# A change to a kernel

A Trainium2 kernel in raw Bass. Each change is traced through the code before it is run; then its result is given, and at the end why.

## The inputs

From the reference program:

~~~python
D_MODEL = 1024
BATCH = 1
SEQ = 256
DEPTH = 2
CHUNK = 64
N_MIXERS = 4
Q_BLOCK = 128
EPS = 1e-6
GMLP_CHUNK = 128
GMLP_WIDTH = 1024
GMLP_GROUPS = 8
GMLP_GROUP_DIM = GMLP_WIDTH // GMLP_GROUPS
DIFF_HEADS = 8
DIFF_HEAD_DIM = 64
DIFF_V_DIM = 2 * DIFF_HEAD_DIM
FOX_HEADS = 16
FOX_HEAD_DIM = 64
RNN_WIDTH = 1280
RNN_BLOCKS = 16
RNN_BLOCK_DIM = RNN_WIDTH // RNN_BLOCKS
RNN_CONV = 4
RGLRU_C = 8.0
D_FF = 2816
FFN_CONV = 3
REL_BUCKETS = 32
REL_MAX_DIST = 128
N_A = (DEPTH - 0 + N_MIXERS - 1) // N_MIXERS
N_B = (DEPTH - 1 + N_MIXERS - 1) // N_MIXERS
N_C = (DEPTH - 2 + N_MIXERS - 1) // N_MIXERS
N_D = (DEPTH - 3 + N_MIXERS - 1) // N_MIXERS
DEPTH_2 = 1
D_MIX = D_MODEL
MLA_HEADS = 8
MLA_NOPE = 64
MLA_ROPE = 32
MLA_V = 64
MLA_Q_RANK = 384
MLA_KV_RANK = 256
ROPE_BASE = 10000.0
MOBA_HEADS = 8
MOBA_HEAD_DIM = 64
MOBA_BLOCK = 256
MOBA_TOPK = 3
FFN_RES = 0.5
NEG_INF = -1e30
D_IN = sum(IN_SPLITS)
D_CAT = MLA_HEADS * MLA_V + MOBA_HEADS * MOBA_HEAD_DIM
def setup_inputs(seed=0):
    out = dict(first_inputs(seed))
    for name, value in second_inputs(seed + 1).items():
        if name != "x":
            out[name + "_2"] = value
    return out
def setup_inputs(seed=0):
    import zlib
    import numpy as np
    out = dict(_drawn_inputs(seed))
    spreads = {}
    factors = {'ffn_conv_b': 4.255,
     'ffn1_norm_2': 8.0,
     'mix_norm_2': 8.0,
     'mla_q_norm_2': 8.0,
     'mla_kv_norm_2': 8.0,
     'ffn2_norm_2': 23.134,
     'final_norm_2': 7.412}
    for name, (base, spread) in spreads.items():
        noise = np.random.default_rng([zlib.crc32(name.encode()), seed]).standard_normal(out[name].shape)
        drawn = base * np.exp(spread * noise) if base else spread * noise
        out[name] = __import__('jax').numpy.asarray(drawn.astype(out[name].dtype))
    for name, factor in factors.items():
        out[name] = (out[name] * factor).astype(out[name].dtype)
    return out
~~~

## The kernel

This version passes the check below. Parts that the changes do not touch are left out, as marked.

~~~python
import math
from contextlib import ExitStack
import concourse.bass as bass
from concourse import mybir
F32 = mybir.dt.float32
F32R = mybir.dt.float32r
I32 = mybir.dt.int32
ALU = mybir.AluOpType
ACT = mybir.ActivationFunctionType
AX_X = mybir.AxisListType.X
P = 128
T = 256
TT = T // P
D = 1024
KT = D // P
FF = 2816
NF = FF // P
W = 1024
RING = 6
EPS = 1e-6
# ... lines 21 to 27 stand in the diff
LAMBDA_INIT = 0.8 - 0.6 * math.exp(-0.3 * 1)
REL = 384
# ... lines 30 to 32 left out
DIFF = FFN0 + 3 * NF
FFN1 = DIFF + 4 * KT
FFN2 = FFN1 + 3 * NF
MIX = FFN2 + 3 * NF
# ... lines 37 to 49 left out
K_ID, K_PERM, K_MASK, K_INV = 0, P, 2 * P, 2 * P + SC
N_CST = K_INV + 1
PRE_G = [C_NORM, C_NORM + 2 * KT, C_NORM + 4 * KT, C_NORM + 6 * KT,
# ... lines 53 to 61 left out
def build_program(nc, io):
    with ExitStack() as ctx:
        def sb(name, shape, dt=F32):
            return ctx.enter_context(nc.sbuf_tensor(name, shape, dt))
        def ps(name, shape):
            return ctx.enter_context(nc.psum_tensor(name, shape, F32))
        def sem(name):
            return ctx.enter_context(nc.semaphore(name))
# ... lines 70 to 75 left out
        AH = sb("a_high", [P, KT, T], F32R)
        AL = sb("a_low", [P, KT, T], F32R)
        c4h = sb("c4_high", [P, T], F32R)
        c4l = sb("c4_low", [P, T], F32R)
        sq = sb("sq", [P, KT, T])
        big1 = sb("big1", [P, 2048])
        big2 = sb("big2", [P, 2048])
        big3 = sb("big3", [P, 2048])
        wa = sb("wa", [P, 2, 2, SC])
        wb = sb("wb", [P, 2, 2, SC])
        wc = sb("wc", [P, 2, 2, SC])
        qk = sb("qk", [P, 2, 2, T])
# ... lines 88 to 94 stand in the diff
        ones = sb("ones", [P, P])
        rbc = sb("rbc", [P, T])
        rt = sb("rt", [P, TT])
        diag = sb("diag", [P, 4, P])
# ... lines 99 to 105 stand in the diff
        lnr = sb("lnr", [P, TT])
        nm, sm, rs = (sb(n, [P, 2, 4]) for n in ("nm", "sm", "rs"))
        lamc = sb("lamc", [P, 2])
        ss = sb("ss", [P, TT, HEADS])
        ssd = sb("ssd", [P, TT, HEADS])
        ssr = sb("ssr", [P, TT, HEADS])
        lamrow = sb("lamrow", [P, 4, DIFF_D])
        lams = sb("lams", [P, 4])
        subg = sb("subg", [P, 1])
# ... lines 115 to 117 left out
        G = ps("G", [P, 2, 512])
        Y = ps("Y", [P, KT, T])
        Z = ps("Z", [P, 512])
        PB = ps("PB", [P, 512])
        Yb = Y[:].rearrange("p (b j) t -> p b (j t)", b=4)
        ident = cst[:, K_ID:K_ID + P]
        vg = big1[:].rearrange("p (t c) -> p t c", t=TT)
        u8 = big2[:].rearrange("p (k t) -> p k t", k=KT)
        wsT = big3[:, 0:D]
        off = big3[:, D:2 * D].rearrange("p (g t) -> p g t", g=KT)
        bsrow = wc[:].rearrange("p a b c -> p (a b c)")[:, 0:D]
        otok = big2[:].rearrange("p (t e d) -> p t e d", t=TT, e=HEADS)
        mobaV = big1[:, 0:1024].rearrange("p (t c) -> p t c", t=TT)
        mlaV = big1[:, 1024:2048].rearrange("p (t c) -> p t c", t=TT)
        qT = big2[:].rearrange("p (e t) -> p e t", e=HEADS)
        kT = big3[:].rearrange("p (e t) -> p e t", e=HEADS)
# ... lines 134 to 142 stand in the diff
        CH = [AH[:, k, :] for k in range(4)] + [c4h[:]]
        CL = [AL[:, k, :] for k in range(4)] + [c4l[:]]
        ld = [sem(f"landed{s}") for s in range(RING)]
        hi = sem("high_split")
        lo = sem("low_split")
        used = sem("panels_used")
        x_in = [sem(f"x_in{k}") for k in range(4)]
        par_in, cst_in, ws_in, rel_in, pos_in, lam_in, out_sem = (
            sem(n) for n in ("par_in", "cst_in", "ws_in", "rel_in", "pos_in", "lam_in", "out_stored"))
        consts = sem("consts_set")
        ws_masked, rowsum_r, off_r = sem("ws_masked"), sem("rowsum_r"), sem("off_r")
        relt_ps, relt_r, rel_wr, rel_rd, bias_r = (
            sem(n) for n in ("relt_ps", "relt_r", "rel_written", "rel_read", "bias_r"))
        pos_r, ang_r, sin_r, tab_r, dist_r = (sem(n) for n in ("pos_r", "ang_r", "sin_r", "tables_r", "dist_r"))
# ... lines 157 to 162 left out
        xr, cv0, cva, cv, ac_r, pr, hh, hl = (
            sem(n) for n in ("ffn_in", "tap2", "tap1", "conv_r", "gated", "product", "hid_high", "hid_low"))
        vg_r, mv_s, lnsd_r, vhat_r, ug_r, u_r, m_r, vp_r, s_r = (
            sem(n) for n in ("vg_r", "mean_var", "lnsd_r", "vhat_r", "ug_r", "u_r", "mixed_r", "vp_r", "s_r"))
        ah, al = sem("a_high_r"), sem("a_low_r")
        v_r, qk_r, sc_r, nm_r, ex_r, at_r, T_r, pt_r, pv_r, ov_r, ss_r, ot_r = (
            sem(n) for n in ("v_r", "qk_r", "scores_r", "negmax_r", "exp_r", "attn_r", "turned", "turned_r",
                             "pv_r", "ov_r", "ss_r", "out_turned"))
# ... lines 171 to 178 stand in the diff
        scratch_ap = scratch.ap()
        block = ctx.enter_context(nc.Block())
        def linker(eng, s):
            n = [0]
            def link(ins):
                n[0] += 1
# ... lines 185 to 191 stand in the diff
        @block.sync
        def _(sp):
            panels = io["panels"]
            def load(n, j):
                sp.dma_start(raw[:, j, :], panels[n]).then_inc(ld[j], 16)
# ... lines 197 to 204 stand in the diff
                    sp.wait_ge(lo, i * RING + (j + 1 - RING))
                    load(i * RING + j, j)
            for n in range(turns * RING, PANELS):
                sp.wait_ge(lo, n + 1 - RING)
# ... lines 209 to 214 left out
        def _(pool):
            link = linker(pool, pc)
# ... lines 217 to 241 left out
            for bits in (6, 15, 24, None):
                part = rest if bits is None else math.floor(rest * 2.0 ** bits) / 2.0 ** bits
# ... lines 244 to 247 left out
            for q, c0, n in ((0, 0, P), (1, P, T)):
# ... lines 249 to 253 left out
                link(g.tensor_scalar(tmp[:, 0:n], d, 0.0, 2.0, ALU.max, ALU.mult))
                link(g.tensor_tensor(d, tmp[:, 0:n], d, ALU.subtract))
            g.tensor_tensor(dist[:], dist[:], cst[:, K_MASK:K_MASK + SC], ALU.subtract).then_inc(dist_r, 1)
# ... lines 257 to 264 stand in the diff
                    g.tensor_tensor(h[:, j, :], h[:, j, :], u8[:, j, :], ALU.add).then_inc(h_r, 1)
            for b in POST:
# ... lines 267 to 279 stand in the diff
            def split(n, j, turn):
                act.wait_ge(ld[j], turn * 16 + 16)
                s.copy(WH[:, j, :], raw[:, j, :]).then_inc(hi, 1)
            def splits(first, last):
                for n in range(first, last + 1):
                    if n >= RING:
                        act.wait_ge(used, n - RING + 1)
                    split(n, n % RING, n // RING)
            loads = [-1]
            def preload(func):
                loads[0] += 1
                s.activation(junk[:, loads[0]:loads[0] + 1], eps[:], func)
            def stat(b, post):
                k = stat_at(b, post)
                act.wait_ge(st_ms, k + 1)
                s.activation(rbc[:], PB[:, 0:T], ACT.Sqrt, bias=eps[:], scale=1.0 / D).then_inc(st_std, 1)
# ... lines 296 to 374 left out
            def exps(a):
                b = a % 2
                act.wait_ge(nm_r, a + 1)
                if a >= 2:
                    act.wait_ge(at_r, a - 1)
                for m in range(2):
                    s.activation(wb[:, b, m, 0:P], wa[:, b, m, 0:P], ACT.Exp, bias=nm[:, b, m:m + 1],
                                 accum_out=sm[:, b, m:m + 1])
                    last = s.activation(wb[:, b, m, P:SC], wa[:, b, m, P:SC], ACT.Exp, bias=nm[:, b, 2 + m:3 + m],
                                        accum_out=sm[:, b, 2 + m:3 + m])
                last.then_inc(ex_r, 1)
            def turned_out(a, m):
                act.wait_ge(T_r, seen_turns(a, m) + 1)
# ... lines 388 to 395 stand in the diff
                          io["lam"].to_broadcast([P, 4 * DIFF_D])).then_inc(lam_in, 16)
# ... lines 397 to 402 left out
            act.wait_ge(used, 2 * 4)
            for t in range(TT):
                for c in range(2):
                    s.activation(vg[:, t, c * 512:(c + 1) * 512], Yb[:, 2 * c + t, :],
                                 ACT.Gelu_apprx_tanh, scale=rt[:, t:t + 1]).then_inc(vg_r, 1)
            splits(12, 13)
# ... lines 409 to 426 stand in the diff
            preload(ACT.Exp)
            s.activation(lams[:, 2:4], lams[:, 0:2], ACT.Exp).then_inc(lam_e, 1)
# ... lines 429 to 432 left out
            act.wait_ge(used, DIFF + 8)
            for c in range(2):
# ... lines 435 to 460 stand in the diff
            ffn(2, FFN2, False)
# ... lines 462 to 479 left out
            act.wait_ge(used, B + 10)
            for t in range(TT):
                s.activation(mobaV[:, t, :], Yb[:, t, :], ACT.Copy, scale=rt[:, t:t + 1]).then_inc(v_r, 1)
            splits(B + 15, B + 18)
# ... lines 484 to 525 stand in the diff
            ffn(3, FFN3, False)
            boundary(7)
        @block.vector
        def _(dve):
            v = nc.vector
            link = linker(dve, dv)
            def split(j):
                v.tensor_tensor(WL[:, j, :], raw[:, j, :], WH[:, j, :].bitcast(F32), ALU.subtract).then_inc(lo, 1)
            def splits(first, last):
                for n in range(first, last + 1):
                    dve.wait_ge(hi, n + 1)
                    split(n % RING)
            def stat(b, post):
                k = stat_at(b, post)
                dve.wait_ge(st_std, k + 1)
                v.reciprocal(rbc[:], rbc[:]).then_inc(st_bc, 1)
                dve.wait_ge(st_bc, k + 1)
# ... lines 543 to 585 left out
            def spread(ap, n):
                return ap.unsqueeze(1).to_broadcast([ap.shape[0], n, ap.shape[1]])
# ... lines 588 to 641 left out
            def evac_qk(a, n_used, scale):
                g = a % 2 if a < HEADS else (a - 7) % 2
                dve.wait_ge(used, n_used)
                v.scalar_tensor_tensor(out=qk[:, a % 2, 0, :], in0=G[:, g, 0:T], scalar=scale, in1=rbc[:],
                                       op0=ALU.mult, op1=ALU.mult)
                v.tensor_tensor(qk[:, a % 2, 1, :], G[:, g, T:2 * T], rbc[:], ALU.mult).then_inc(qk_r, 1)
# ... lines 648 to 654 stand in the diff
                elif a < 12:
# ... lines 656 to 664 left out
            def weigh(a):
# ... lines 666 to 715 left out
            def u_pair(k):
                dve.wait_ge(used, 10 + 2 * k)
                if k >= 2:
# ... lines 719 to 728 stand in the diff
                    out=sq[:, k, :].rearrange("p (n t) -> p n t", n=2),
                    in0=Y[:, k, :].rearrange("p (n t) -> p n t", n=2),
# ... lines 731 to 754 stand in the diff
            v.tensor_scalar(subg[:], par[:, C_SUB:C_SUB + 1], 1.0 - LAMBDA_INIT, None, ALU.mult)
            ffn(0, FFN0, True)
            dve.wait_ge(lam_e, 1)
            v.scalar_tensor_tensor(out=lams[:, 0:1], in0=lams[:, 3:4], scalar=-LAMBDA_INIT, in1=lams[:, 2:3],
                                   op0=ALU.add, op1=ALU.subtract).then_inc(lam_r, 1)
# ... lines 760 to 797 stand in the diff
            ffn(2, FFN2, False)
# ... lines 799 to 801 left out
            for k in range(3):
                dve.wait_ge(used, B + 2 * k + 2)
# ... lines 804 to 819 left out
            for t in range(4):
                last = v.tensor_scalar(diag[:, t, :], ident, rtc[:, t:t + 1], None, ALU.mult)
            last.then_inc(cdiag, 1)
# ... lines 823 to 835 stand in the diff
            evac_qk(8, B + 12, DIFF_D ** -0.5)
# ... lines 837 to 842 left out
            def outs(a):
# ... lines 844 to 850 left out
                last.then_inc(ov_r, 1)
            def low_out(a):
# ... lines 853 to 870 stand in the diff
                                G[0:64, (11 + u) % 2, :].rearrange("p (m t) -> p m t", m=2),
                                spread(rkv[0:64, :], 2), ALU.mult).then_inc(mk_r, 1)
# ... lines 873 to 876 left out
            weigh(9)
# ... lines 878 to 920 stand in the diff
            ffn(3, FFN3, False)
            boundary(7)
        @block.tensor
        def _(pe):
            mm = nc.tensor.matmul
            def ready(n):
                pe.wait_ge(hi, n + 1)
                pe.wait_ge(lo, n + 1)
            def product(out, j, c, w, xh, xl, first, last, skip=False):
                mm(out, WH[:, j, c:c + w], xh, start=first, stop=False, skip_group_check=skip)
                mm(out, WH[:, j, c:c + w], xl, start=False, stop=False, skip_group_check=skip)
                return mm(out, WL[:, j, c:c + w], xh, start=False, stop=last, skip_group_check=skip)
            def tile_out(n, j, out):
                ready(n)
                for k in range(KT):
                    last = product(out, j, k * P, P, XH[:, k, :], XL[:, k, :], k == 0, k == KT - 1)
                last.then_inc(used, 1)
# ... lines 938 to 943 left out
            def stat(b):
                pe.wait_ge(h_acc, b + 1)
                add_up(0, True, True)
# ... lines 947 to 961 left out
            def rows_step(n, k0, outs, b=None):
                ready(n)
                j = n % RING
                for k2 in range(2):
# ... lines 966 to 969 left out
                    for t in range(TT):
                        xh, xl = XH[:, k, t * P:(t + 1) * P], XL[:, k, t * P:(t + 1) * P]
                        mm(outs[t], xh, hic, start=k == 0, stop=False)
# ... lines 973 to 986 stand in the diff
                    end = product(Y[:, k, :], j, k * P, P, xh, xl, first and k % 2 == 0, last, skip=True)
                    if last and k in (1, 3, 5):
                        end.then_inc(y_bank, 1)
                end.then_inc(used, 1)
# ... lines 991 to 1025 left out
            def scores(a):
                b = a % 2
                if a < 12:
                    pe.wait_ge(qk_r, a + 1)
                for m in range(2):
                    if a < 12:
# ... lines 1032 to 1039 stand in the diff
            def turn(a, m):
                if a < HEADS:
                    pe.wait_ge(at_r, a + 1)
                else:
                    pe.wait_ge(ex_r, a + 1)
                if seen_turns(a, m):
                    pe.wait_ge(pt_r, seen_turns(a, m))
                if a >= 10 and m == 0:
                    pe.wait_ge(al, HEADS + (12 if a == 12 else a - 1))
                src = wc[:, a % 2, 0, :] if a < HEADS else wb[:, a % 2, m, :]
                for c in range(3):
                    last = nc.tensor.transpose(PB[:, c * P:(c + 1) * P], src[:, c * P:(c + 1) * P], ident)
                last.then_inc(T_r, 1)
            def weigh_values(a, m):
# ... lines 1054 to 1064 left out
                if a < HEADS or m == 1:
                    last.then_inc(pv_r, 1)
            pe.wait_ge(consts, 1)
            pe.wait_ge(rel_in, 16)
            mm(Z[0:HEADS, 0:REL], relw[:, 0:HEADS], relw[:, HEADS:HEADS + REL], start=True, stop=True)\
# ... lines 1070 to 1080 stand in the diff
                if k >= 4 and k % 2 == 0:
                    pe.wait_ge(ug_r, k // 2 - 1)
# ... lines 1083 to 1093 left out
            for k in range(KT):
                pe.wait_ge(al, k + 1)
                n = GMLP + 16 + k
                rows_into_y(n, n % RING, AH[:, k, :], AL[:, k, :], k == 0, k == KT - 1)
            post(1)
            ffn(0, FFN0, 1)
# ... lines 1100 to 1138 stand in the diff
            ffn(2, FFN2, 4)
            B = MIX
# ... lines 1141 to 1166 left out
            def moba_pair(j):
                if j == 0:
                    pe.wait_ge(cu_r, 3)
                elif j == 1:
                    pe.wait_ge(kr_r, 1)
                elif j >= 2:
                    pe.wait_ge(qk_r, HEADS + j - 1)
                for m in range(2):
                    n = B + 10 + 2 * j + m
                    tile_out(n, n % RING, G[:, (j + 1) % 2, m * T:(m + 1) * T])
# ... lines 1177 to 1207 stand in the diff
                if u % 2 == 0:
                    ready(n)
# ... lines 1210 to 1215 left out
            def mla_v():
# ... lines 1217 to 1228 left out
            def pair_out(a):
                pe.wait_ge(ov_r, a + 1)
                if a in (11, 15):
                    pe.wait_ge(al, HEADS + a)
                else:
                    pe.wait_ge(pt_r, seen_turns(a + 1, 1) + 1)
                for t in range(TT):
                    last = nc.tensor.transpose(PB[:, t * P:(t + 1) * P], otk[:, a % 2, t, :], ident)
                last.then_inc(ot_r, 1)
# ... lines 1238 to 1244 left out
            scores(8)
            moba_pair(2)
# ... lines 1247 to 1261 stand in the diff
                    pe.wait_ge(nm_r, a + 1)
                    scores(a + 1)
# ... lines 1264 to 1290 left out
def _mix_panels(w_in, w_uq, w_ukv, w_out):
    import numpy as np
    c = _feature_panels(w_in[:, 0:Q_RANK + KV_RANK])
    kr = _feature_panels(np.tile(w_in[:, 640:672], (1, 4)))
# ... lines 1295 to 1305 stand in the diff
    return np.concatenate([c, kr, mv, pairs, uq, uk, uv, rows[4:], rows[:4]])
def _cols(v):
# ... lines 1308 to 1315 left out
def _consts():
    import numpy as np
    c = np.zeros((P, N_CST), np.float32)
    c[:, K_ID:K_ID + P] = np.eye(P)
# ... lines 1320 to 1331 stand in the diff
    import concourse.bacc as _bacc
    from concourse.bass_utils import run_bass_kernel_spmd as _run
# ... lines 1334 to 1367 left out
    io = {k[3:]: nc.dram_tensor(k, v.shape, mybir.dt.from_np(v.dtype), kind="ExternalInput").ap()
          for k, v in arrays.items()}
# ... lines 1370 to 1374 left out
~~~

## The check

Each version is built for the chip and then run in the instruction-level simulator with its race detector on. The run must end, and the outputs must be finite and agree with the reference within bounds. A version can fail by a data race, a semaphore race, a deadlock, NaN or inf, wrong values, a read of memory that it has not written, or a refusal by the build. The simulator fills memory that was never written with NaN and refuses most reads of bytes that still belong to an earlier tile.

## Change 1, to the kernel above

~~~diff
--- before.py
+++ after.py
@@ -21,7 +21,7 @@
 NEG = -1.0e30
 HEADS = 8
 DIFF_D = 64
-QD = 96
+QD, RD = 96, 32
 ROT = 64
 Q_RANK, KV_RANK = 384, 256
 SC = P + T
@@ -88,7 +88,7 @@
         otk = sb("otk", [P, 2, TT, P])
         bias = sb("bias", [P, HEADS, SC])
         dist = sb("dist", [P, SC])
-        cosk, sink, cosq, sinq = (sb(n, [P, T]) for n in ("cosk", "sink", "cosq", "sinq"))
+        cosk, sink, facq = (sb(n, [P, T]) for n in ("cosk", "sink", "facq"))
         krt, rot = sb("krt", [P, T]), sb("rot", [P, T])
         par = sb("par", [P, N_PAR])
         cst = sb("cst", [P, N_CST])
@@ -99,7 +99,7 @@
         rtc = sb("rtc", [P, 4])
         stdc = sb("stdc", [P, 4])
         eps = sb("eps", [P, 1])
-        junk = sb("junk", [P, 24])
+        junk = sb("junk", [P, 32])
         lnst = sb("lnst", [P, TT, 2, 6])
         lnmv = sb("lnmv", [P, TT, 2])
         lnsd = sb("lnsd", [P, TT])
@@ -134,9 +134,7 @@
         craw = wa[:].rearrange("p a b c -> p (a b c)")[:, 0:5 * T].rearrange("p (k t) -> p k t", k=5)
         csq = wb[:].rearrange("p a b c -> p (a b c)")[:, 0:5 * T].rearrange("p (k t) -> p k t", k=5)
         sqb = sq[:].rearrange("p (b j) t -> p b (j t)", b=4)
-        qrot = sq[:, 0:2, :].rearrange("p e t -> p (e t)")
-        qraw = sq[:, 2:4, :].rearrange("p e t -> p (e t)")
-        CR, SR, rkv = sq[:, 4, :], sq[:, 5, :], sq[:, 6, :]
+        CR, rkv = sq[:, 4, :], sq[:, 6, :]
         relw = otk[:].rearrange("p a b c -> p (a b c)")[0:32, 0:HEADS + REL]
         lamp = otk[:, 1, :, 0:DIFF_D]
         relt = qk[:].rearrange("p a b c -> p (a b c)")[0:HEADS, 0:REL]
@@ -171,8 +169,7 @@
         ssd_r, on_r = sem("ssd_r"), sem("on_r")
         cu_r, csq_r, cms, cstd, cdiag, cbc, ch_r, cl_r, kr_ps, kr_r = (
             sem(n) for n in ("cu_r", "csq_r", "cms", "cstd", "cdiag", "cbc", "ch_r", "cl_r", "kr_ps", "kr_r"))
-        kt_rot, qu_ps, qraw_r, qt_r, qp_r, q2_r, mq_r, mk_r, mlav_r = (
-            sem(n) for n in ("kt_rot", "qu_ps", "qraw_r", "qt_r", "qp_r", "q2_r", "mq_r", "mk_r", "mlav_r"))
+        kt_rot, qu_ps, qt_r, mk_r, mlav_r = (sem(n) for n in ("kt_rot", "qu_ps", "qt_r", "mk_r", "mlav_r"))
         ku_ps = sem("ku_ps")
         dv, pc, ac = sem("vector_chain"), sem("pool_chain"), sem("scalar_chain")
         scratch = nc.dram_tensor("rel_rows", [HEADS, P * REL], F32)
@@ -185,7 +182,7 @@
                 ins.then_inc(s, 1)
                 eng.wait_ge(s, n[0])
             return link
-        Q_DONE = [(qu_ps, 1), (qu_ps, 2), (used, MIX + 20), (used, MIX + 21)]
+        Q_DONE = [(qu_ps, 1), (qu_ps, 2), (qu_ps, 3), (used, MIX + 21)]
         K_DONE = [(ku_ps, 1), (used, MIX + 22), (ku_ps, 2), (used, MIX + 23)]
         def seen_turns(a, m):
             return a if a < HEADS else HEADS + 2 * (a - HEADS) + m
@@ -197,8 +194,11 @@
             sp.dma_start(par[:], io["params"]).then_inc(par_in, 16)
             for k in range(4):
                 sp.dma_start(h[:, 2 * k:2 * k + 2, :], io["x"][:, 2 * k:2 * k + 2, :]).then_inc(x_in[k], 16)
-            for n in range(RING):
-                load(n, n)
+                if k < 3:
+                    load(2 * k, 2 * k)
+                    load(2 * k + 1, 2 * k + 1)
+            sp.dma_start(wsT, io["w_s"]).then_inc(ws_in, 16)
+            sp.dma_start(bsrow, io["b_s"].to_broadcast([P, D])).then_inc(ws_in, 16)
             turns = PANELS // RING
             with sp.Fori(1, turns) as i:
                 for j in range(RING):
@@ -257,8 +257,9 @@
             pool.wait_ge(sin_r, 1)
             link(g.tensor_tensor(cosk[:], cosk[:], cosk[:], ALU.mult))
             link(g.tensor_scalar(cosk[:], cosk[:], -2.0, 1.0, ALU.mult, ALU.add))
-            g.tensor_scalar(cosq[:], cosk[:], QD ** -0.5, None, ALU.mult)
-            g.tensor_scalar(sinq[:], sink[:], QD ** -0.5, None, ALU.mult).then_inc(tab_r, 1)
+            link(g.tensor_scalar(facq[0:QD, :], cosk[0:QD, :], QD ** -0.5, None, ALU.mult))
+            g.tensor_scalar(facq[QD:P, :], sink[QD:P, :], QD ** -0.5, None, ALU.mult).then_inc(tab_r, 1)
+            pool.wait_ge(tab_r, 1)
             def add_branch(b):
                 for j in range(KT):
                     pool.wait_ge(t_r, KT * (b - 1) + j + 1)
@@ -267,13 +268,8 @@
                 add_branch(b)
             pool.wait_ge(h_r, KT * len(POST))
             pool.wait_ge(kr_r, 1)
-            g.tensor_copy(kT[ROT:QD, :, :], krt[ROT:QD, :].unsqueeze(1).to_broadcast([QD - ROT, HEADS, T]))\
+            g.tensor_copy(kT[ROT:P, :, :], krt[ROT:P, :].unsqueeze(1).to_broadcast([P - ROT, HEADS, T]))\
                 .then_inc(kt_rot, 1)
-            for u in range(4):
-                pool.wait_ge(q2_r, u + 1)
-                dst = qT[ROT:QD, 2 * u:2 * u + 2, :]
-                g.tensor_tensor(dst, dst, qrot[ROT:QD, :].rearrange("p (e t) -> p e t", e=2), ALU.add)\
-                    .then_inc(mq_r, 1)
         @block.scalar
         def _(act):
             s = nc.scalar
@@ -388,8 +384,6 @@
                 s.copy(wc[:, a % 2, 1 if a < HEADS else m, :], PB[:, 0:SC]).then_inc(pt_r, 1)
             act.dma_start(relw, io["rel"]).then_inc(rel_in, 16)
             act.dma_start(cst[:], io["consts"]).then_inc(cst_in, 16)
-            act.dma_start(wsT, io["w_s"]).then_inc(ws_in, 16)
-            act.dma_start(bsrow, io["b_s"].to_broadcast([P, D])).then_inc(ws_in, 16)
             act.dma_start(posi[:, 0:T], io["pos_row"].to_broadcast([P, T])).then_inc(pos_in, 16)
             act.dma_start(posi[:, T:T + TT], io["pos_col"]).then_inc(pos_in, 16)
             act.dma_start(lamrow[:].rearrange("p a b -> p (a b)"),
@@ -409,18 +403,28 @@
             act.wait_ge(mv_s, 1)
             s.activation(lnsd[:], lnmv[:, :, 1], ACT.Sqrt, bias=eps[:]).then_inc(lnsd_r, 1)
             preload(ACT.Gelu_apprx_tanh)
-            for k in range(4):
+            def gate_u(k):
                 act.wait_ge(ug_r, k + 1)
                 s.activation(u8[:, 2 * k:2 * k + 2, :], wa[:, k % 2, :, 0:T], ACT.Gelu_apprx_tanh).then_inc(u_r, 1)
-                splits(14 + 2 * k, 15 + 2 * k)
+            def high_s(k):
+                act.wait_ge(s_r, k + 1)
+                s.copy(AH[:, k, :], sq[:, k, :]).then_inc(ah, 1)
+            gate_u(0)
+            splits(14, 15)
+            gate_u(1)
+            splits(16, 17)
+            for k in range(4):
+                high_s(k)
+            gate_u(2)
+            splits(18, 19)
+            high_s(4), high_s(5)
+            gate_u(3)
+            high_s(6), high_s(7)
+            splits(20, 22)
             act.wait_ge(ang_r, 1)
             s.activation(sink[:], posf[:, 0, 0:T], ACT.Sin)
             s.activation(cosk[:], posf[:, 0, 0:T], ACT.Sin, scale=0.5).then_inc(sin_r, 1)
-            for k in range(KT):
-                act.wait_ge(s_r, k + 1)
-                s.copy(AH[:, k, :], sq[:, k, :]).then_inc(ah, 1)
-                if k >= 1:
-                    splits(21 + k, 21 + k)
+            splits(23, 28)
             boundary(1)
             ffn(0, FFN0, True)
             act.wait_ge(lam_s, 1)
@@ -435,26 +439,45 @@
                 for t in range(TT):
                     s.activation(vg[:, t, c * 512:(c + 1) * 512], Yb[:, 2 * c + t, :],
                                  ACT.Copy, scale=rt[:, t:t + 1]).then_inc(v_r, 1)
-            for k in range(HEADS + 2):
-                if k < HEADS:
-                    splits(DIFF + 13 + 2 * k, DIFF + 14 + 2 * k)
+            def squares_out(e):
+                act.wait_ge(ov_r, e + 1)
+                for t in range(TT):
+                    last = s.activation(sq[:, t, 0:P], otok[:, t, e, :], ACT.Square, accum_out=ss[:, t, e:e + 1])
+                return last
+            def rms_out(first, end, n):
+                preload(ACT.Sqrt)
+                act.wait_ge(ac, n)
+                s.activation(ssd[:, :, first:end], ss[:, :, first:end], ACT.Sqrt, bias=eps[:], scale=1.0 / P)\
+                    .then_inc(ssd_r, 1)
+            def high_head(e):
+                act.wait_ge(ot_r, e + 1)
+                s.activation(AH[:, e, :], G[:, e % 2, 0:T], ACT.Copy, scale=subg[:]).then_inc(ah, 1)
+            for k in range(HEADS):
+                splits(DIFF + 13 + 2 * k, DIFF + 14 + 2 * k)
                 if k >= 2:
                     turned_out(k - 2, 0)
-                if 1 <= k <= HEADS:
+                if k == HEADS - 1:
+                    rms_out(0, 5, 1)
+                    preload(ACT.Exp)
+                if k >= 1:
                     exps(k - 1)
                 if k >= 2:
-                    act.wait_ge(ov_r, k - 1)
-                    for t in range(TT):
-                        last = s.activation(sq[:, t, 0:P], otok[:, t, k - 2, :], ACT.Square,
-                                            accum_out=ss[:, t, k - 2:k - 1])
-                    if k == HEADS + 1:
+                    last = squares_out(k - 2)
+                    if k == 6:
                         last.then_inc(ac, 1)
-            act.wait_ge(ac, 1)
-            s.activation(ssd[:], ss[:], ACT.Sqrt, bias=eps[:], scale=1.0 / P).then_inc(ssd_r, 1)
-            for e in range(HEADS):
-                act.wait_ge(ot_r, e + 1)
-                s.activation(AH[:, e, :], (PB, Z)[e % 2][:, 0:T], ACT.Copy, scale=subg[:]).then_inc(ah, 1)
-                splits(DIFF + 29 + e, DIFF + 29 + e)
+            exps(7)
+            turned_out(6, 0)
+            high_head(0), high_head(1)
+            turned_out(7, 0)
+            squares_out(6)
+            splits(DIFF + 29, DIFF + 29)
+            high_head(2)
+            squares_out(7).then_inc(ac, 1)
+            rms_out(5, HEADS, 2)
+            for e in range(3, HEADS):
+                high_head(e)
+                splits(DIFF + 27 + e, DIFF + 27 + e)
+            splits(DIFF + 35, DIFF + 36)
             boundary(3)
             ffn(1, FFN1, True)
             boundary(4)
@@ -484,42 +507,35 @@
             def cast(a):
                 act.wait_ge(ot_r, a + 1)
                 s.copy(AH[:, a - 4 if a < 12 else a - 12, :], PB[:, 0:T]).then_inc(ah, 1)
-            def raw_q(u):
-                act.wait_ge(*Q_DONE[u])
-                if u >= 1:
-                    act.wait_ge(qp_r, u)
-                s.copy(qraw[0:QD, :], G[0:QD, (7 + u) % 2, :]).then_inc(qraw_r, 1)
             exps(8)
             turned_out(8, 0), turned_out(8, 1)
             splits(B + 19, B + 21)
             exps(9)
             turned_out(9, 0), turned_out(9, 1)
+            cast(8)
             splits(B + 22, B + 23)
-            exps(10), cast(8), raw_q(0)
+            exps(10)
             turned_out(10, 0), turned_out(10, 1)
-            exps(11), cast(9)
+            cast(9)
+            exps(11)
             splits(B + 24, B + 24)
-            turned_out(11, 0)
-            raw_q(1)
-            turned_out(11, 1)
+            turned_out(11, 0), turned_out(11, 1)
             cast(10)
-            raw_q(2)
-            splits(B + 25, B + 25)
-            raw_q(3)
+            splits(B + 25, B + 26)
             cast(11)
-            splits(B + 26, B + 28)
+            exps(12)
+            splits(B + 27, B + 28)
             act.wait_ge(used, B + 24)
             for t in range(TT):
                 s.activation(mlaV[:, t, :], G[:, 1 - t, :], ACT.Copy, scale=rtc[:, 2 + t:3 + t]).then_inc(mlav_r, 1)
             splits(B + 29, B + 29)
-            exps(12)
             for a in range(12, 16):
                 turned_out(a, 0), turned_out(a, 1)
-                if a < 15:
-                    exps(a + 1)
                 if a > 12:
                     cast(a - 1)
                 splits(B + 18 + a, B + 18 + a)
+                if a < 15:
+                    exps(a + 1)
             cast(15)
             splits(B + 34, B + 36)
             boundary(6)
@@ -648,7 +664,7 @@
             def combine(a):
                 b = a % 2
                 dve.wait_ge(sc_r, a + 1)
-                src = (G[:] if a >= 12 else Yb[:, 2 * b:2 * b + 2, :])[:, :, 0:SC]
+                src = (G[:] if a > 12 else Yb[:, 2 * b:2 * b + 2, :])[:, :, 0:SC]
                 out = wa[:, b, :, :]
                 if a < HEADS:
                     link(v.tensor_tensor(out, src, spread(bias[:, a, :], 2), ALU.add))
@@ -719,10 +735,15 @@
                     dve.wait_ge(u_r, k - 1)
                 v.tensor_tensor(wa[:, k % 2, :, 0:T], G[:, k % 2, :].rearrange("p (m t) -> p m t", m=2),
                                 spread(rbc[:], 2), ALU.mult).then_inc(ug_r, 1)
+            def gate(k):
+                dve.wait_ge(u_r, k // 2 + 1)
+                v.tensor_tensor(sq[:, k, :], sq[:, k, :], u8[:, k, :], ALU.mult).then_inc(s_r, 1)
+            def a_low(k):
+                dve.wait_ge(ah, k + 1)
+                v.tensor_tensor(AL[:, k, :], sq[:, k, :], AH[:, k, :].bitcast(F32), ALU.subtract).then_inc(al, 1)
             u_pair(0)
             splits(14, 15)
             u_pair(1)
-            splits(16, 17)
             for k in range(KT):
                 dve.wait_ge(m_r, k // 2 + 1)
                 last = v.scalar_tensor_tensor(
@@ -731,24 +752,22 @@
                     scalar=par[:, C_LNG + k:C_LNG + k + 1], in1=spread(off[:, k, :], 2),
                     op0=ALU.mult, op1=ALU.add)
             last.then_inc(vp_r, 1)
+            splits(16, 17)
             dve.wait_ge(vp_r, 1)
+            for k in range(4):
+                gate(k)
             u_pair(2)
+            for k in range(4):
+                a_low(k)
             splits(18, 19)
+            gate(4), gate(5)
             u_pair(3)
-            splits(20, 21)
+            a_low(4), a_low(5)
+            gate(6), gate(7)
+            a_low(6), a_low(7)
+            splits(20, 22)
             dve.wait_ge(lam_in, 16)
-            def a_low(k):
-                dve.wait_ge(ah, k + 1)
-                v.tensor_tensor(AL[:, k, :], sq[:, k, :], AH[:, k, :].bitcast(F32), ALU.subtract).then_inc(al, 1)
-            for k in range(KT):
-                dve.wait_ge(u_r, k // 2 + 1)
-                v.tensor_tensor(sq[:, k, :], sq[:, k, :], u8[:, k, :], ALU.mult).then_inc(s_r, 1)
-                if k >= 1:
-                    a_low(k - 1)
-                if k >= 2:
-                    splits(20 + k, 20 + k)
-            a_low(KT - 1)
-            splits(28, 28)
+            splits(23, 28)
             boundary(1)
             link(v.tensor_tensor(lamp, lamrow[:, 0:4:2, :], lamrow[:, 1:4:2, :], ALU.mult))
             v.tensor_reduce(lams[:, 0:2], lamp, AX_X, ALU.add).then_inc(lam_s, 1)
@@ -760,38 +779,54 @@
             boundary(2)
             splits(DIFF + 8, DIFF + 12)
             dve.wait_ge(bias_r, 1)
-            for k in range(HEADS + 2):
-                if k < HEADS:
-                    evac_qk(k, DIFF + 10 + 2 * k, DIFF_D ** -0.5)
-                    splits(DIFF + 13 + 2 * k, DIFF + 13 + 2 * k)
-                if 1 <= k <= HEADS:
+            def head_values(e):
+                dve.wait_ge(pv_r, e + 1)
+                for t in range(TT):
+                    last = v.tensor_scalar(otok[:, t, e, :], Z[:, T + t * P:T + (t + 1) * P],
+                                           rs[:, e % 2, 2 * t:2 * t + 1], None, ALU.mult)
+                last.then_inc(ov_r, 1)
+            def inverse_rms(first, end, n):
+                dve.wait_ge(ssd_r, n)
+                link(v.reciprocal(ssr[:, :, first:end], ssd[:, :, first:end]))
+            def norm_head(e):
+                for t in range(TT):
+                    last = v.tensor_scalar(otok[:, t, e, :], otok[:, t, e, :], ssr[:, t, e:e + 1], None, ALU.mult)
+                last.then_inc(on_r, 1)
+            def low_head(e):
+                dve.wait_ge(ah, HEADS + e + 1)
+                v.scalar_tensor_tensor(out=AL[:, e, :], in0=G[:, e % 2, 0:T], scalar=subg[:],
+                                       in1=AH[:, e, :].bitcast(F32), op0=ALU.mult, op1=ALU.subtract).then_inc(al, 1)
+            for k in range(HEADS):
+                evac_qk(k, DIFF + 10 + 2 * k, DIFF_D ** -0.5)
+                splits(DIFF + 13 + 2 * k, DIFF + 13 + 2 * k)
+                if k >= 1:
                     combine(k - 1)
-                if k < HEADS:
-                    splits(DIFF + 14 + 2 * k, DIFF + 14 + 2 * k)
+                splits(DIFF + 14 + 2 * k, DIFF + 14 + 2 * k)
                 if k >= 2:
-                    dve.wait_ge(pv_r, k - 1)
-                    for t in range(TT):
-                        last = v.tensor_scalar(otok[:, t, k - 2, :], Z[:, T + t * P:T + (t + 1) * P],
-                                               rs[:, k % 2, 2 * t:2 * t + 1], None, ALU.mult)
-                    last.then_inc(ov_r, 1)
-                if 1 <= k <= HEADS:
+                    head_values(k - 2)
+                if k == HEADS - 1:
+                    combine(7)
+                    inverse_rms(0, 5, 1)
+                    norm_head(0)
+                if k >= 1:
                     weigh(k - 1)
-            dve.wait_ge(ssd_r, 1)
-            link(v.reciprocal(ssr[:], ssd[:]))
-            for k in range(HEADS + 1):
-                if k < HEADS:
-                    for t in range(TT):
-                        last = v.tensor_scalar(otok[:, t, k, :], otok[:, t, k, :], ssr[:, t, k:k + 1], None, ALU.mult)
-                    last.then_inc(on_r, 1)
-                if k >= 1:
-                    e = k - 1
-                    dve.wait_ge(ah, HEADS + k)
-                    v.scalar_tensor_tensor(out=AL[:, e, :], in0=(PB, Z)[e % 2][:, 0:T], scalar=subg[:],
-                                           in1=AH[:, e, :].bitcast(F32), op0=ALU.mult, op1=ALU.subtract)\
-                        .then_inc(al, 1)
-                    if k >= 2:
-                        splits(DIFF + 27 + k, DIFF + 27 + k)
-            splits(DIFF + 36, DIFF + 36)
+            norm_head(1)
+            weigh(7)
+            low_head(0), low_head(1)
+            head_values(6)
+            norm_head(2)
+            splits(DIFF + 29, DIFF + 29)
+            head_values(7)
+            norm_head(3)
+            low_head(2)
+            norm_head(4)
+            inverse_rms(5, HEADS, 2)
+            for e in range(3, HEADS):
+                if e < HEADS - 2:
+                    norm_head(e + 2)
+                low_head(e)
+                splits(DIFF + 27 + e, DIFF + 27 + e)
+            splits(DIFF + 35, DIFF + 36)
             boundary(3)
             ffn(1, FFN1, True)
             boundary(4)
@@ -823,13 +858,12 @@
             splits(B + 12, B + 12)
             dve.wait_ge(tab_r, 1)
             dve.wait_ge(kr_ps, 1)
-            v.tensor_tensor(rot[ROT:QD, :], G[ROT:QD, 0, 0:T], sink[ROT:QD, :], ALU.mult)
-            link(v.tensor_tensor(krt[ROT:QD, :], krt[ROT:QD, :], cosk[ROT:QD, :], ALU.mult))
-            v.tensor_tensor(krt[ROT:QD, :], krt[ROT:QD, :], rot[ROT:QD, :], ALU.add).then_inc(kr_r, 1)
+            v.tensor_tensor(rot[ROT:P, :], G[ROT:P, 0, 0:T], sink[ROT:P, :], ALU.mult)
+            link(v.tensor_tensor(krt[ROT:P, :], krt[ROT:P, :], cosk[ROT:P, :], ALU.mult))
+            v.tensor_tensor(krt[ROT:P, :], krt[ROT:P, :], rot[ROT:P, :], ALU.add).then_inc(kr_r, 1)
             splits(B + 13, B + 13)
             dve.wait_ge(cbc, 1)
-            v.tensor_tensor(CR[0:QD, :], cosq[0:QD, :], PB[0:QD, 0:T], ALU.mult)
-            v.tensor_tensor(SR[ROT:QD, :], sinq[ROT:QD, :], PB[ROT:QD, 0:T], ALU.mult)
+            v.tensor_tensor(CR, facq[:], PB[:, 0:T], ALU.mult)
             link(v.tensor_copy(rkv[0:64, :], PB[0:64, T:2 * T]))
             splits(B + 14, B + 15)
             dve.wait_ge(dist_r, 1)
@@ -853,18 +887,10 @@
                 dve.wait_ge(ah, HEADS + a + 1)
                 k = a - 4 if a < 12 else a - 12
                 v.tensor_tensor(AL[:, k, :], PB[:, 0:T], AH[:, k, :].bitcast(F32), ALU.subtract).then_inc(al, 1)
-            def q_plain(u):
-                dve.wait_ge(qraw_r, u + 1)
-                v.tensor_tensor(qT[0:QD, 2 * u:2 * u + 2, :],
-                                G[0:QD, (7 + u) % 2, :].rearrange("p (m t) -> p m t", m=2),
-                                spread(CR[0:QD, :], 2), ALU.mult).then_inc(qt_r, 1)
-            def q_turned(u):
-                dve.wait_ge(qp_r, u + 1)
-                if u >= 1:
-                    dve.wait_ge(mq_r, u)
-                v.tensor_tensor(qrot[ROT:QD, :].rearrange("p (m t) -> p m t", m=2),
-                                G[ROT:QD, (7 + u) % 2, :].rearrange("p (m t) -> p m t", m=2),
-                                spread(SR[ROT:QD, :], 2), ALU.mult).then_inc(q2_r, 1)
+            def queries(u):
+                dve.wait_ge(*Q_DONE[u])
+                v.tensor_tensor(qT[:, 2 * u:2 * u + 2, :], G[:, (7 + u) % 2, :].rearrange("p (m t) -> p m t", m=2),
+                                spread(CR, 2), ALU.mult).then_inc(qt_r, 1)
             def keys(u):
                 dve.wait_ge(*K_DONE[u])
                 v.tensor_tensor(kT[0:64, 2 * u:2 * u + 2, :],
@@ -878,43 +904,39 @@
             combine(10)
             low_out(8)
             splits(B + 22, B + 23)
-            q_plain(0)
+            queries(0)
             outs(9)
             weigh(10)
             combine(11)
             low_out(9)
-            q_plain(1)
+            queries(1)
             splits(B + 24, B + 24)
             outs(10)
             weigh(11)
-            q_turned(0)
+            queries(2)
             low_out(10)
-            q_plain(2)
             splits(B + 25, B + 25)
+            queries(3)
             outs(11)
-            q_turned(1)
-            q_plain(3)
-            q_turned(2)
+            keys(0)
+            splits(B + 26, B + 26)
             low_out(11)
-            splits(B + 26, B + 26)
-            keys(0)
-            q_turned(3)
             keys(1)
+            combine(12)
+            keys(2)
             splits(B + 27, B + 27)
-            keys(2)
+            weigh(12)
             keys(3)
             splits(B + 28, B + 29)
-            combine(12)
-            weigh(12)
             for a in range(12, 16):
                 if a < 15:
                     combine(a + 1)
                 if a > 12:
                     low_out(a - 1)
+                splits(B + 18 + a, B + 18 + a)
                 outs(a)
                 if a < 15:
                     weigh(a + 1)
-                splits(B + 18 + a, B + 18 + a)
             low_out(15)
             splits(B + 34, B + 36)
             boundary(6)
@@ -973,14 +995,21 @@
                         mm(outs[t], xh, loc, start=False, stop=False)
                         last = mm(outs[t], xl, hic, start=False, stop=k == KT - 1)
                 last.then_inc(used, 1)
+            def row_sums():
+                pe.wait_ge(ws_masked, 1)
+                for c in range(2):
+                    last = mm(G[:, c, :], ones[:], wsT[:, c * 512:(c + 1) * 512], start=True, stop=True)
+                last.then_inc(rowsum_r, 1)
             def all_rows(n, b):
                 for q in range(4):
                     for c in range(2):
                         if b in POST and q == 0:
                             pe.wait_ge(t_r, KT * (b - 1) + 4 * c + 4)
                         rows_step(n + 2 * q + c, 2 * q, [Yb[:, 2 * c + t, :] for t in range(TT)], b)
-                    if q == 2 and b > 0:
+                    if q == 2:
                         stat(b)
+                        if b == 0:
+                            row_sums()
             def rows_into_y(n, j, xh, xl, first, last):
                 ready(n)
                 for k in range(KT):
@@ -1032,8 +1061,8 @@
                         out = Yb[:, 2 * b + m, :]
                         q, k = qk[64 * m:64 * m + 64, b, 0, :], qk[64 * m:64 * m + 64, b, 1, :]
                     else:
-                        out = G[:, m, :]
-                        q, k = qT[0:QD, 2 * (a - 12) + m, :], kT[0:QD, 2 * (a - 12) + m, :]
+                        out = Yb[:, m, :] if a == 12 else G[:, m, :]
+                        q, k = qT[:, 2 * (a - 12) + m, :], kT[:, 2 * (a - 12) + m, :]
                     mm(out[:, 0:P], q[:, 0:P], k[:, 0:P], start=True, stop=True)
                     last = mm(out[:, P:SC], q[:, P:T], k[:, :], start=True, stop=True)
                 last.then_inc(sc_r, 1)
@@ -1070,11 +1099,6 @@
                 .then_inc(relt_ps, 1)
             pe.wait_ge(relt_r, 1)
             all_rows(GMLP, 0)
-            pe.wait_ge(ws_masked, 1)
-            for c in range(2):
-                last = mm(G[:, c, :], ones[:], wsT[:, c * 512:(c + 1) * 512], start=True, stop=True)
-            last.then_inc(rowsum_r, 1)
-            stat(0)
             token_rms(0)
             pe.wait_ge(off_r, 1)
             for k in range(KT):
@@ -1100,39 +1124,42 @@
             post(2)
             all_rows(DIFF, 2)
             token_rms(2)
-            for k in range(HEADS + 2):
-                if k < HEADS:
-                    if k >= 2:
-                        pe.wait_ge(qk_r, k - 1)
-                    for m in range(2):
-                        n = DIFF + 8 + 2 * k + m
-                        tile_out(n, n % RING, G[:, k % 2, m * T:(m + 1) * T])
+            for k in range(HEADS):
+                if k >= 2:
+                    pe.wait_ge(qk_r, k - 1)
+                for m in range(2):
+                    n = DIFF + 8 + 2 * k + m
+                    tile_out(n, n % RING, G[:, k % 2, m * T:(m + 1) * T])
                 if k >= 2:
                     turn(k - 2, 0)
                 if k == 1:
                     pe.wait_ge(v_r, 4)
-                if 1 <= k <= HEADS:
+                if k >= 1:
                     scores(k - 1)
                 if k >= 2:
                     weigh_values(k - 2, 0)
             def head_out(e):
                 pe.wait_ge(on_r, e + 1)
-                if e >= 2:
-                    pe.wait_ge(al, HEADS + e - 1)
-                else:
-                    pe.wait_ge(pt_r, HEADS)
+                pe.wait_ge(al, HEADS + e - 1) if e >= 2 else pe.wait_ge(qk_r, HEADS)
                 for t in range(TT):
-                    last = nc.tensor.transpose((PB, Z)[e % 2][:, t * P:(t + 1) * P],
-                                               otok[:, t, e, :], ident)
+                    last = nc.tensor.transpose(G[:, e % 2, t * P:(t + 1) * P], otok[:, t, e, :], ident)
                 last.then_inc(ot_r, 1)
-            head_out(0)
-            head_out(1)
-            for k in range(KT):
-                pe.wait_ge(al, HEADS + k + 1)
-                n = DIFF + 24 + k
-                rows_into_y(n, n % RING, AH[:, k, :], AL[:, k, :], k == 0, k == KT - 1)
-                if k + 2 < HEADS:
-                    head_out(k + 2)
+            def head_rows(e):
+                pe.wait_ge(al, HEADS + e + 1)
+                n = DIFF + 24 + e
+                rows_into_y(n, n % RING, AH[:, e, :], AL[:, e, :], e == 0, e == KT - 1)
+            scores(7)
+            turn(6, 0)
+            head_out(0), head_out(1)
+            weigh_values(6, 0)
+            turn(7, 0)
+            pe.wait_ge(nm_r, HEADS)
+            head_rows(0)
+            weigh_values(7, 0)
+            for e in range(1, HEADS):
+                if e + 1 < HEADS:
+                    head_out(e + 1)
+                head_rows(e)
             post(3)
             ffn(1, FFN1, 3)
             post(4)
@@ -1177,31 +1204,25 @@
             def mla_q(u):
                 if u == 0:
                     pe.wait_ge(cl_r, 5)
-                    pe.wait_ge(qk_r, 11)
-                elif u == 1:
-                    pe.wait_ge(qk_r, 12)
+                if u < 2:
+                    pe.wait_ge(qk_r, 11 + u)
                 else:
-                    pe.wait_ge(q2_r, u - 1)
+                    pe.wait_ge(qt_r, u - 1)
                 for m in range(2):
-                    e = 2 * u + m
-                    n = B + 18 + e // 3
-                    if e % 3 == 0:
-                        ready(n)
                     for k in range(3):
-                        last = product(G[0:QD, (7 + u) % 2, m * T:(m + 1) * T], n % RING, (e % 3 * 3 + k) * QD, QD,
+                        blk = 3 * (2 * u + m) + k
+                        n = B + 18 + blk // 8
+                        if blk % 8 == 0:
+                            ready(n)
+                        last = product(G[:, (7 + u) % 2, m * T:(m + 1) * T], n % RING, blk % 8 * P, P,
                                        CH[k], CL[k], k == 0, k == 2)
-                    if e % 3 == 2 or e == HEADS - 1:
-                        last.then_inc(used, 1)
-                    elif m == 1:
-                        last.then_inc(qu_ps, 1)
-            def mla_turn(u):
-                pe.wait_ge(qraw_r, u + 1)
-                pe.wait_ge(qt_r, u + 1)
-                mm(G[0:QD, (7 + u) % 2, :], cst[0:QD, K_PERM:K_PERM + QD], qraw[0:QD, :],
-                   start=True, stop=True).then_inc(qp_r, 1)
+                        if blk % 8 == 7:
+                            last.then_inc(used, 1)
+                if u < 3:
+                    last.then_inc(qu_ps, 1)
             def mla_k(u):
                 if u < 2:
-                    pe.wait_ge(q2_r, u + 3)
+                    pe.wait_ge(qt_r, u + 3)
                 else:
                     pe.wait_ge(mk_r, u - 1)
                 n = B + 21 + u // 2
@@ -1247,15 +1268,15 @@
             turn(8, 0), scores(9), turn(8, 1), weigh_values(8, 0), moba_pair(3), weigh_values(8, 1)
             turn(9, 0), scores(10), turn(9, 1), weigh_values(9, 0), pair_out(8), mla_q(0), weigh_values(9, 1)
             turn(10, 0), scores(11), turn(10, 1), weigh_values(10, 0), pair_out(9), mla_q(1), weigh_values(10, 1)
-            turn(11, 0), mla_turn(0), turn(11, 1), weigh_values(11, 0), pair_out(10), mla_q(2), weigh_values(11, 1)
-            mla_turn(1), mla_q(3), mla_turn(2), pair_out(11), mla_k(0), mla_turn(3)
-            mla_k(1), mla_k(2), mla_k(3), mla_v()
-            pe.wait_ge(mlav_r, 2)
-            pe.wait_ge(mq_r, 4)
+            turn(11, 0), mla_q(2), turn(11, 1), weigh_values(11, 0), pair_out(10), mla_q(3), weigh_values(11, 1)
+            mla_k(0), pair_out(11), mla_k(1)
+            pe.wait_ge(mk_r, 1)
             pe.wait_ge(kt_rot, 1)
             scores(12)
-            pe.wait_ge(nm_r, 12)
+            mla_k(2), mla_k(3), mla_v()
+            pe.wait_ge(nm_r, 13)
             out_rows(0)
+            pe.wait_ge(mlav_r, 2)
             for a in range(12, 16):
                 turn(a, 0)
                 if a < 15:
@@ -1295,11 +1316,9 @@
     mv = _token_panels(w_in[:, 1696:2208])
     mq, mk = _feature_panels(w_in[:, 672:1184]), _feature_panels(w_in[:, 1184:1696])
     pairs = np.stack([mq, mk], axis=1).reshape(8, P, W)
-    uq = np.zeros((3, P, W), w_uq.dtype)
-    heads = w_uq.reshape(3, P, HEADS, QD).transpose(1, 2, 0, 3).reshape(P, HEADS * 3 * QD)
-    for j in range(3):
-        part = heads[:, j * 9 * QD:(j + 1) * 9 * QD]
-        uq[j, :, 0:part.shape[1]] = part
+    heads = w_uq.reshape(3, P, HEADS, QD)
+    heads = np.concatenate([heads, heads[..., ROT + RD // 2:], heads[..., ROT:ROT + RD // 2]], axis=3)
+    uq = heads.transpose(1, 2, 0, 3).reshape(P, 3, W).transpose(1, 0, 2)
     uk = w_ukv.reshape(2, P, 2, 4, P).transpose(2, 1, 3, 0, 4).reshape(2, P, W)
     uv = w_ukv.reshape(2, P, HEADS, 2, 64)[:, :, :, 1].transpose(1, 0, 2, 3).reshape(1, P, W)
     rows = _row_panels(w_out)
@@ -1320,12 +1339,14 @@
     for i in range(16):
         c[ROT + 16 + i, K_PERM + ROT + i] = -1.0
         c[ROT + i, K_PERM + ROT + 16 + i] = 1.0
+        c[QD + 16 + i, K_PERM + QD + i] = 1.0
+        c[QD + i, K_PERM + QD + 16 + i] = 1.0
     q, k = np.arange(T)[:, None], np.arange(T)[None, :]
     mask = np.where(k <= q, 0.0, NEG)
     c[:, K_MASK:K_MASK + P] = mask[0:P, 0:P]
     c[:, K_MASK + P:K_MASK + SC] = mask[P:T]
     inv = np.power(np.float32(10000.0), -np.arange(16, dtype=np.float32) * np.float32(2.0) / np.float32(32))
-    c[ROT:QD, K_INV] = np.tile(inv, 2)
+    c[ROT:P, K_INV] = np.concatenate([inv, inv, -inv, inv])
     return c
 def kernel(**inputs):
     import numpy as np
~~~

### Trace

1. Hunks in order.
- `QD, RD = 96, 32`; `facq` replaces `cosq, sinq`; `junk` 24 to 32; `qrot`, `qraw`, `SR` and semaphores `qraw_r, qp_r, q2_r, mq_r` go.
- `Q_DONE[2]` becomes `(qu_ps, 3)`.
- SP: panels 0..5 interleaved with x; the `wsT`, `bsrow` DMAs move there from ACT.
- Pool: `facq`, wait `tab_r`; `kT[64:128]` copy; `mq_r` loop gone.
- ACT, DVE: gMLP order, diff-attention tail, mix order. Combined stats in two parts (`ac`, `ssd_r` reach 2).
- PE: `stat(0)` and `row_sums` inside `all_rows`; `head_out` into G; `scores(12)` into Yb 0,1; 128-wide query blocks.
- Host: `uq` packing, K_PERM and K_INV for rows 96..127.

2. Loads. k=0,1,2 issue panels 0..5 once each, so `ld[j]` reaches 16 as before. `ws_in` still gets 32 from two DMAs on one queue. The consumer's wait is left out and its total is unchanged.

3. Does the wider query give the same score? Block index is 3h+k; 24 blocks of 128 are 3072 = 3 panels of 1024, so `reshape(P, 3, W)` fits. Rows 96..111 of a query hold q2 and rows 112..127 hold q1. `facq` there is sin times the scale, with `-inv` first: -sin, then +sin. Keys: rows 96..111 come from the 4-fold tile of k1, rows 112..127 from k2. The new K_PERM entries put k2 at 96+i and k1 at 112+i, both +1; times `sink` this gives k1 cos - k2 sin and k2 cos + k1 sin. Sum: q1 cos k1' + q2 cos k2' - q2 sin k1' + q1 sin k2', the rotated product. Rows 0..63 have inv 0, hence cos 1. The algebra closes.

4. Do negative angles survive? `cosk` is 1-2 sin²(x/2), even in x, and the sine is odd. The range reduction is mostly left out; a rounding to nearest is symmetric. This stays open, as an unseen line.

5. Who writes the new rows? `facq[0:QD]` and `facq[QD:P]` cover 128 partitions, starting at 0 and 96, in SBUF, legal for Pool. The first is linked; the second raises `tab_r`, and DVE waits `tab_r` before `CR`. `krt[ROT:P]` comes from a tiled feature panel of 128 outputs; its first write is left out.

6. `row_sums` at q==2. PE has `used` = 6 there. Panels 6 and 7 need `used` 1 and 2 in ACT's `splits`, so they can be split while PE waits on `h_acc` or `ws_masked`. Their producers are left out. Nothing printed makes them depend on row panels 6 and 7.

7. gMLP, first trips. DVE raises `ug_r` 1 and 2, then waits `m_r`. PE at k=4 waits `ug_r` 1 and at k=6 `ug_r` 2, both given, and panels 14, 15 are already split, so these waits do not keep PE from the mixing. Gates 0..3 need `u_r` 2; ACT runs `gate_u(1)` before `high_s`. ACT's `splits(16, 17)` need `used` 11 and 12: given. `u_pair(2)` writes `wa[0]` after `u_r` 1. `gate_u(2)` follows four `high_s`, which need `s_r` 4 only. `gate(4)` needs `u_r` 3, after `ug_r` 3: given. ACT's panel 22 needs `used` 17, that is row panel 16, which needs `al` 1 and its split: given. Does `rows_into_y` overwrite Y under the DVE read? `al` 1 follows `dve.wait_ge(vp_r, 1)`; closed.

8. Diff attention, k=7. ACT: `turned_out(5,0)`, `rms_out(0,5,1)` with `ac` 1 from `squares_out(4)` at k=6, then `exps(6)`. DVE: `combine(6)`, `head_values(5)`, `combine(7)` wanting `sc_r` 8. PE issues `scores(7)` straight after `weigh_values(5,0)` and does not need weigh(6). Its target Yb 2,3 was last read by `combine(5)`, and `turn(5)` waited `at_r` 6. `combine(7)` overwrites `wa[1]`; weigh(5) at k=6 stands behind `exps(5)`. Closed.

9. Tail. PE: `turn(6)`, head_out(0) (`on_r` 1, `qk_r` 8), head_out(1) (`on_r` 2, raised before weigh(7)), `weigh_values(6)`, `turn(7)` (`at_r` 8, from weigh(7), from `exps(7)`, which ACT runs first). ACT: `turned_out(6)`, heads 0,1, `turned_out(7)`, `squares_out(6)`. DVE: low heads 0,1, then `head_values(6)` on `pv_r` 7. No cycle. `head_rows(0)` overwrites Y: `pe.wait_ge(nm_r, HEADS)` puts `combine(7)` before it. `head_out(e)` for e>=2 reuses G[e%2] after `al` 8+e-1, which is `low_head(e-2)`, itself behind the ACT read. ACT on G[1] beside DVE on G[0] is two banks. The Trainium skill's PSUM page makes the bank by quadrant the unit to guard; this holds.

10. Second statistics. `squares_out(7)` raises `ac` to 2, `rms_out(5,8,2)` raises `ssd_r` to 2, then `inverse_rms(5,8,2)` is linked. Norms 0..4 use the first part; 5, 6, 7 run at e=3,4,5. `ss`, `ssd`, `ssr` slices are disjoint. Each norm in place follows ACT's square read through `ssd_r`. Last panels: 35 and 36 need `used` DIFF+30 and +31, reached by head_rows(6). Three more `preload` columns against eight more of `junk` close too.

11. Mix queries. u=0: blocks 0..5; u=1: 6..11, `used` at 7, ready at 8; u=2: 12..17, `used` at 15, ready at 16; u=3: 18..23, `used` = B+21. The `qu_ps` increments fall on 5, 11, 17, none being a `used` block. This matches `Q_DONE`. G banks are 1,0,1,0; u=2 waits `qt_r` 1, u=3 `qt_r` 2, mla_k(0) `qt_r` 3 and mla_k(1) `qt_r` 4: each previous reader is done.

12. Mix cycle check. ACT `splits(B+24)` needs `used` B+19: block 7 in mla_q(1), before turn(11,0). Splits 25, 26 need B+20 and B+21: mla_q(2), mla_q(3), fed by queries(0) and (1). cast(10) needs pair_out(10), with `pt_r` 16 from turned_out(11,1), earlier on ACT. cast(11) needs `ov_r` 12 and `al` 19: outs(11) and low_out(10), neither behind cast(11). `combine(12)` needs `sc_r` 13: PE waits `mk_r` 1, from keys(0), earlier on DVE. exps(12) then unblocks ACT's 27, 28; weigh(12) unblocks keys(3). No ring.

13. `scores(12)` in Yb 0,1: last read by combine(10), before exps(10) and turn(10). Only `a > 12` reads G, matching PE. `out_rows(0)` waits `nm_r` 13, so combine(12) has left Y. scores(13) writes G after `mlav_r` 2. exps(12) rewrites `wb[0]` after turned_out(10,1), so turn(10) has read it. In the last loop, exps(a+1) after cast(a-1): pair_out(a-1) needs turned_out(a,1) and outs(a-1), both earlier. DVE's split of B+18+a before outs(a) needs ACT's cast(a-1) and low_out(a-1), also earlier.

14. No fault was found. The riskiest new access is head_rows(0) into Y while late heads are combined, closed by `pe.wait_ge(nm_r, HEADS)`. Remaining doubt lies in left-out lines: angle reduction, `h_acc` and `ws_masked` placement, other uses of `ac`. The forecast is a pass.

Verdict before the run: it passes the check (chance of passing: 80 in 100).

### Result

The version passed the check.

## Why change 1 passed

A near version failed with a data race:

~~~text
RaceCondition: Single-core race (core 0)
READ(big2) without proper synchronization with prior op WRITE(big2) which is DVE instruction #507, but this READ is only synchronized with DVE instructions through #501.
Prior Instruction I-2290 : DVE TensorScalarPtr out=[dt.float32@big2_set+896:[[2048, 128], [1, 128]]] in=[dt.float32@big2_set+896:[[2048, 128], [1, 128]], dt.float32@ssr_set+7:[[16, 128], [1, 1]]] op0=AluOpType.mult reverse0=False op1=AluOpType.bypass reverse1=False apply_transpose=False is_tensor_scalar_addr=False is_scalar_tensor_tensor=False is_tensor_tensor_scan=False negate_second_output=False 
[cut]
~~~

From that version to this one:

~~~diff
--- before.py
+++ after.py
@@ -826,6 +826,4 @@
                     norm_head(e + 2)
                 low_head(e)
-                if e == HEADS - 3:
-                    norm_head(HEADS - 1)
                 splits(DIFF + 27 + e, DIFF + 27 + e)
             splits(DIFF + 35, DIFF + 36)
~~~

The risky place is the in-place normalisation of `otok` in the reordered tail. `norm_head` must run exactly once per head, before PE reads that head. Heads 0 to 4 are normalised before the loop. Then `if e < HEADS - 2:` with `norm_head(e + 2)` gives heads 5, 6 and 7 at e = 3, 4 and 5. So `on_r` ends at 8, and `pe.wait_ge(on_r, e + 1)` in `head_out(7)` waits for the only normalisation of head 7.

The near version added `norm_head(HEADS - 1)` at e = 5, after `low_head(5)`, a second pass over head 7. The message's operands fit either pass: `big2` offset 896 is 7 × 128, head 7 at t = 0, scaled in place by `ssr` column 7. The eighth `on_r` increment had already come from the first pass, and the `al` value that `head_out(7)` wants, 14, comes from `low_head(5)`, just before the extra write. Neither wait covers the second pass, but DVE #507 is the first pass, and both cover that. The reader is likely the second pass itself, on DVE; the message does not name it. Had the second pass landed before the PE transpose in `head_out(7)`, head 7 would have been scaled twice (not run).

The deciding rule comes from the code's counts and the message: program order does not order a VectorE read after an earlier VectorE write; a wait or an explicit drain that covers that write must stand between them.

On a chip. No chip run of this version is shown, and a pass in the simulator leaves that open.

The trace in hindsight. The forecast was right. Step 10 decided it: it placed norms 5, 6 and 7 at e = 3, 4 and 5, each once, and step 9 gave the `al` wait for G reuse. Step 10 did not match the eight `on_r` increments to the wait of `head_out(7)`. Step 14 named the write of Y by `head_rows(0)` as riskiest instead. Steps 4 and 6 rested on left-out lines (angle reduction, `h_acc`, `ws_masked`), and steps 5 and 7 partly did. The pass settles those doubts for the simulator only.

To carry over. When a pipelined tail that updates a buffer in place is reordered, list every call per index, and check that each index is updated once and that the reader's counted wait reaches its last update.
